# A change to a kernel

A Trainium2 kernel in raw Bass. Each change is traced through the code before it is run; then its result is given, and at the end why.

## The inputs

From the reference program:

~~~python
D_MODEL = 1024
BATCH = 1
SEQ = 1024
DEPTH = 2
GRID_W = 64
CTX_LEN = 256
N_MOD = 6
EPS = 1e-6
ROPE_BASE = 10000.0
QBLK = 128
NEG_INF = -1e30
A_HEADS = 12
A_NOPE = 64
A_ROPE = 32
A_QK = A_NOPE + A_ROPE
A_V = 64
A_Q_LORA = 256
A_KV_LORA = 128
A_IN = A_Q_LORA + A_KV_LORA + A_ROPE
B_GROUPS = 4
B_GDIM = 64
B_WIDTH = B_GROUPS * B_GDIM
EVEN_IN = A_IN + B_WIDTH
EVEN_MIX = A_HEADS * A_V + B_WIDTH
C_HEADS = 12
C_KV_HEADS = 4
C_GROUP = C_HEADS // C_KV_HEADS
C_HDIM = 64
C_WINDOW = 128
C_QW = C_HEADS * C_HDIM
C_KW = C_KV_HEADS * C_HDIM
D_GROUPS = 4
D_GDIM = 64
D_WIDTH = D_GROUPS * D_GDIM
D_WINDOWS = (2, 4, 8, 16)
ODD_IN = C_QW + 2 * C_KW + D_WIDTH
ODD_MIX = C_QW + D_WIDTH
D_FF = 2816
CONV_W = 3
N_EVEN = (DEPTH + 1) // 2
N_ODD = DEPTH // 2
kernel_name = 'hybrid_mla_fnet_swa_pool_dit'
_drawn_inputs = setup_inputs
def setup_inputs(seed: int = 0) -> dict:
    key = jax.random.key(seed)
    ks = iter(jax.random.split(key, 32))
    D = D_MODEL
    def nrm(shape, scale):
        return jax.random.normal(next(ks), shape, jnp.float32) * scale
    def gain(shape):
        return 1.0 + nrm(shape, 0.02)
    return {
        'x': nrm((BATCH, SEQ, D), 1.0),
        'c': nrm((BATCH, D), 1.0),
        'ctx': nrm((BATCH, CTX_LEN, D), 1.0),
        'c_ctx': nrm((D,), 1.0),
        'mod_w': nrm((DEPTH, D, N_MOD * D), 0.5 * D ** -0.5),
        'mod_b': nrm((DEPTH, N_MOD * D), 0.01),
        'norm1_g': gain((DEPTH, D)),
        'norm2_g': gain((DEPTH, D)),
        'mla_w_in': nrm((N_EVEN, D, EVEN_IN), D ** -0.5),
        'mla_cq_g': gain((N_EVEN, A_Q_LORA)),
        'mla_ckv_g': gain((N_EVEN, A_KV_LORA)),
        'mla_w_uq': nrm((N_EVEN, A_Q_LORA, A_HEADS * A_QK), A_Q_LORA ** -0.5),
        'mla_w_ukv': nrm((N_EVEN, A_KV_LORA, A_HEADS * (A_NOPE + A_V)), A_KV_LORA ** -0.5),
        'mla_q_g': gain((N_EVEN, A_QK)),
        'mla_k_g': gain((N_EVEN, A_QK)),
        'fnet_w': nrm((N_EVEN, B_GROUPS, B_GDIM, B_GDIM), B_GDIM ** -0.5),
        'even_w_out': nrm((N_EVEN, EVEN_MIX, D), EVEN_MIX ** -0.5),
        'win_w_in': nrm((N_ODD, D, ODD_IN), D ** -0.5),
        'win_q_g': gain((N_ODD, C_HDIM)),
        'win_k_g': gain((N_ODD, C_HDIM)),
        'win_sink': nrm((N_ODD, C_KV_HEADS, C_GROUP), 0.5),
        'pool_w': nrm((N_ODD, D_GROUPS, D_GDIM, D_GDIM), D_GDIM ** -0.5),
        'pool_scale': 0.5 + nrm((N_ODD, D_WIDTH), 0.1),
        'odd_w_out': nrm((N_ODD, ODD_MIX, D), ODD_MIX ** -0.5),
        'ffn_up': nrm((DEPTH, D, 2 * D_FF), D ** -0.5),
        'ffn_conv_w': nrm((DEPTH, CONV_W, 2 * D_FF), CONV_W ** -0.5),
        'ffn_conv_b': nrm((DEPTH, 2 * D_FF), 0.01),
        'ffn_down': nrm((DEPTH, D_FF, D), D_FF ** -0.5),
    }
def setup_inputs(seed=0):
    import zlib
    import numpy as np
    out = dict(_drawn_inputs(seed))
    spreads = {}
    factors = {'ctx': 3.727,
     'mod_b': 4.363,
     'norm1_g': 8.0,
     'norm2_g': 6.51,
     'mla_cq_g': 8.0,
     'mla_ckv_g': 8.0,
     'mla_q_g': 8.0,
     'mla_k_g': 8.0,
     'win_q_g': 8.0,
     'win_k_g': 8.0,
     'win_sink': 8.0,
     'pool_scale': 4.642,
     'ffn_conv_b': 8.0}
    for name, (base, spread) in spreads.items():
        noise = np.random.default_rng([zlib.crc32(name.encode()), seed]).standard_normal(out[name].shape)
        drawn = base * np.exp(spread * noise) if base else spread * noise
        out[name] = __import__('jax').numpy.asarray(drawn.astype(out[name].dtype))
    for name, factor in factors.items():
        out[name] = (out[name] * factor).astype(out[name].dtype)
    return out
~~~

## The kernel

This version passes the check below. Parts that the changes do not touch are left out, as marked.

~~~python
from contextlib import ExitStack, contextmanager
from itertools import count
import numpy as np
import concourse.bass as bass
from concourse import mybir
F32 = mybir.dt.float32
BF16 = mybir.dt.bfloat16
F32R = mybir.dt.float32r
ALU = mybir.AluOpType
ACT = mybir.ActivationFunctionType
AX_X = mybir.AxisListType.X
ds = bass.ds
P = 128
D = 1024
KT = D // P
SEQ, CTX = 1024, 256
T = SEQ + CTX
# ... lines 18 to 21 left out
BANK = 512
CH = [(0, 512), (512, 1024), (1024, 1280)]
STREAMS = [(0, SEQ, 0), (SEQ, T, 1)]
A_HEADS, A_NOPE, A_ROPE, A_V = 12, 64, 32, 64
A_QK = A_NOPE + A_ROPE
A_SCALE = A_QK ** -0.5
C_HEADS, C_KV, C_HD = 12, 4, 64
C_GROUP = C_HEADS // C_KV
C_SCALE = C_HD ** -0.5
# ... lines 31 to 35 left out
(W_MODB, W_NG, W_CQG, W_CKVG, W_G0, W_G1, W_SINK, W_PS, W_FN, W_PW) = np.cumsum(
    [0, 192, 4 * KT * 2, 2, 1, 2, 2, 12, 2, 256]).tolist()
N_SMALL = W_PW + 256
# ... lines 39 to 72 left out
    rope1 = np.zeros((P, 2, T), np.float32)
# ... lines 74 to 85 left out
    half = np.array([1, 2, 4, 8])
# ... lines 87 to 90 left out
def program(nc, a, out):
    ctx = ExitStack()
    with ctx:
        def sb(name, shape, dt=F32):
            return ctx.enter_context(nc.sbuf_tensor(name, shape, dt))
# ... lines 96 to 103 left out
        X = sb("X", [P, KT, T])
        cst = sb("cst", [P, N_CONST])
        sml = sb("sml", [P, N_SMALL])
# ... lines 107 to 112 left out
        rot1 = sb("rot1", [P, 2, P])
        PS = ctx.enter_context(nc.psum_tensor("PS", [P, 8 * BANK], F32))
# ... lines 115 to 119 left out
        def big(off, *shape):
            assert off + int(np.prod(shape)) <= ARENA, (off, shape, ARENA)
            t = nc.alloc_sbuf_tensor_at(f"part{next(parts)}", [P, *shape], F32, offset=BASE + 4 * off, align_bytes=4)
            return t[(slice(None),) * (1 + len(shape))]
        def place(name, off, *shape):
            assert off + int(np.prod(shape)) <= ARENA, (name, off, ARENA)
            return nc.alloc_sbuf_tensor_at(name, [P, *shape], F32R, offset=BASE + 4 * off)
        def ps(bank, n, rows=slice(0, P)):
            return PS[rows, bank * BANK:bank * BANK + n]
        ident = cst[:, C_IDENT:C_IDENT + P]
        ones = cst[:, C_ONES:C_ONES + P]
        bones = cst[:, C_BONES:C_BONES + P]
# ... lines 132 to 203 left out
                    def high(m):
                        act.wait_ge(s[f"w{m % 2}"], 16 * (m // 2 + 1))
                        if m >= 2:
                            act.wait_ge(s[f"mm{m % 2}"], m // 2)
                        act.activation(Wh[m % 2][:, :, :], W[m % 2], ACT.Copy).then_inc(s[f"high{m % 2}"], 1)
# ... lines 209 to 278 left out
                    def low(m):
                        b = m % 2
                        dve.wait_ge(s[f"high{b}"], m // 2 + 1)
                        dve.tensor_tensor(Wl[b][:, :, :], W[b], Wh[b][:, :, :].bitcast(F32), ALU.subtract)\
                            .then_inc(s[f"low{b}"], 1)
# ... lines 284 to 325 left out
        def split_norm(tag, layer, which, n, uh, ul, lnb, tt1, end=ARENA):
            chunks = [c for c in CH if c[0] < n]
            streams = [x for x in STREAMS if x[0] < n]
            s = {n_: nc.alloc_semaphore(tag + n_) for n_ in ("sq", "sum", "acc", "ln", "rinv", "t", "uh", "ul")}
# ... lines 330 to 386 left out
        def linear(tag, w, rhs, tiles, tokens, woff, take, source=None, norm=None, after=None, reload=False):
# ... lines 388 to 418 left out
                    def high(b, i):
                        act.wait_ge(s[f"w{b}"], 16 * i + 16)
                        act.wait_ge(s[f"mm{b}"], i)
                        act.activation(Wh[b][:, :, :], W[b], ACT.Copy).then_inc(s[f"high{b}"], 1)
# ... lines 423 to 462 left out
                    def low(b, i):
                        dve.wait_ge(s[f"high{b}"], i + 1)
                        dve.tensor_tensor(Wl[b][:, :, :], W[b], Wh[b][:, :, :].bitcast(F32), ALU.subtract)\
                            .then_inc(s[f"low{b}"], 1)
# ... lines 467 to 498 left out
            def take(dve, m, y):
                for lo, hi, v in [x for x in STREAMS if x[0] < tokens]:
                    xs = X[:, ds(m, 1), lo:hi].rearrange("p o n -> p (o n)")
                    op = dve.scalar_tensor_tensor(out=xs, in0=y[:, lo:hi], scalar=moda(layer, which, m, v), in1=xs,
                                                  op0=ALU.mult, op1=ALU.add)
                return op
# ... lines 505 to 509 left out
        def ffn(layer, n, norm, after=None, stored=None):
# ... lines 511 to 514 left out
            with ExitStack() as c2:
# ... lines 516 to 543 left out
                def at_least(eng, name, value):
                    if not (isinstance(value, int) and value <= 0):
                        eng.wait_ge(s[name], value)
# ... lines 547 to 620 left out
                    def high(g, place):
                        g, place = g + place // 4, place % 4
                        q = 4 * g + place
                        act.wait_ge(s[f"w{place % 2}"], 16 * (2 * g + place // 2 + 1))
                        at_least(act, "up", q - 1)
                        act.activation(Wh[place % 2][:, :, :], W[place % 2][:, :, :], ACT.Copy).then_inc(s["hi"], 1)
# ... lines 627 to 672 left out
                def _(dve):
                    def low(g, place):
                        g, place = g + place // 4, place % 4
                        dve.wait_ge(s["hi"], 4 * g + place + 1)
                        dve.tensor_tensor(Wl[place % 2][:, :, :], W[place % 2][:, :, :],
                                          Wh[place % 2][:, :, :].bitcast(F32), ALU.subtract).then_inc(s["lo"], 1)
# ... lines 679 to 696 left out
                    def product(g, t_):
                        dve.wait_ge(s["conv"], 4 * g + 2 * t_ + 2)
                        dve.wait_ge(s["silu"], 2 * g + t_ + 1)
                        at_least(dve, "gl", 2 * g + t_)
                        dve.tensor_tensor(gp[:, :], sg[:, :], cv[:, :], ALU.mult).then_inc(s["mul"], 1)
                        dve.wait_ge(s["gh"], 2 * g + t_ + 1)
                        dve.tensor_tensor(gl[:, t_, :], gp[:, :], gh[:, t_, :].bitcast(F32), ALU.subtract)\
                            .then_inc(s["gl"], 1)
# ... lines 705 to 740 left out
        O_H = O_MIX + KT * T
        O_A = O_H + 6 * T
# ... lines 743 to 747 left out
        H = big(O_H, 6, T)
        def copy_take(dst, tokens):
            def take(dve, m, y):
                return dve.tensor_copy(dst[:, ds(m, 1), :tokens].rearrange("p o n -> p (o n)"), y)
# ... lines 752 to 754 left out
        def latents_and_fourier():
            HALF = SEQ // 2
            o = O_A
            def take(*shape):
                nonlocal o
                v = big(o, *shape)
                o += int(np.prod(shape))
                return v
            sq = take(2, T)
            lnb = take(T)
# ... lines 765 to 778 left out
            with ExitStack() as c2:
# ... lines 780 to 793 left out
                def _(act):
                    act.preload_act_table_set("natural_log_exp_and_others")
                    n = 0
                    for i, (tiles, width, _) in enumerate(parts):
# ... lines 798 to 805 left out
                        act.activation(lnb, PS[:, 3 * i * BANK:3 * i * BANK + T], ACT.Ln, bias=eps[:, 0:1],
                                       scale=1.0 / width).then_inc(s["ln"], 1)
# ... lines 808 to 930 left out
        def heads0():
            o = O_A
            def take(*shape):
                nonlocal o
                v = big(o, *shape)
                o += int(np.prod(shape))
                return v
            qa = [take(T) for _ in range(2)]
            ka = [take(T) for _ in range(2)]
# ... lines 940 to 942 left out
            acc = [Xf[:, n * T:(n + 1) * T] for n in range(2)]
            pr = [Xf[:, 2 * T + n * 2 * BANK:2 * T + (n + 1) * 2 * BANK] for n in range(3)]
            raw = [take(BANK) for _ in range(2)]
            sq = [take(BANK) for _ in range(2)]
            kx = take(T)
            sk = take(T)
            t1 = take(BANK)
            lnb = take(BANK)
            mc = take(26)
            mcb = take(6).bitcast(BF16)
            osb = take(BANK + P)
            rope = H[:, 4:6, :]
            lnr = H[:, 3, :]
            Uf = U[:, :, :].rearrange("p k n -> p (k n)")
            qb = Uf[:, 7800:7800 + T // 2].bitcast(BF16)
            kb = Uf[:, 7800 + T // 2:7800 + T].bitcast(BF16)
            NU = 11
# ... lines 960 to 963 left out
            OB, RB, TB = 3, 4, 6
            NB = [5, 7]
            PB = [RB, TB, RB, TB, RB, RB]
            CO, CS = TB * BANK + CTX, TB * BANK + CTX + P
            with ExitStack() as c2:
# ... lines 969 to 973 left out
                def at_least(eng, name, value):
                    if not (isinstance(value, int) and value <= 0):
                        eng.wait_ge(s[name], value)
# ... lines 977 to 999 left out
                def _(pool):
# ... lines 1001 to 1008 left out
                    def cast(p, w):
                        lo, hi = CH[w % 3]
                        src, dst = (ka[p % 2], kb) if w < 3 else (qa[p % 2], qb)
# ... lines 1012 to 1014 left out
                        pool.tensor_copy(dst[0:A_QK, lo:hi], src[0:A_QK, lo:hi]).then_inc(s["cast"], 1)
# ... lines 1016 to 1175 left out
                def _(act):
                    def project(p, w):
# ... lines 1178 to 1180 left out
                        if w < 3:
                            at_least(act, "out", 6 * p)
                            act.activation(kx[0:64, lo:hi], ps(PB[w], n, slice(0, 64)), ACT.Copy,
                                           scale=sml[0:64, W_G0 + 1:W_G0 + 2]).then_inc(s["rawc"], 1)
                            act.activation(sk[0:64, lo:hi], ps(PB[w], n, slice(0, 64)), ACT.Square).then_inc(s["sq"], 1)
# ... lines 1186 to 1195 left out
                    def inverse(p, w):
# ... lines 1197 to 1200 left out
                        act.activation(lnb[0:96, :n], ps(NB[w % 2], n, slice(0, 96)), ACT.Ln, bias=eps[0:96, 0:1],
                                       scale=1.0 / A_QK).then_inc(s["ln"], 1)
# ... lines 1203 to 1216 left out
                    def exps(h, b, u):
# ... lines 1218 to 1220 left out
                        for i in ((2 * u, 2 * u + 1) if u < 10 else (2 * u,)):
                            act.wait_ge(s["S"], NS * h + i + 1)
                            act.activation(pr[u % 3][:, i % 2 * BANK:i % 2 * BANK + BANK], ps(i % 3, BANK), ACT.Exp,
                                           scale=A_SCALE).then_inc(s["P"], 1)
# ... lines 1225 to 1246 left out
                    act.wait_ge(s["zero"], 1)
                    act.activation(sk[64:96, :], H[0:32, 3, :], ACT.Copy).then_inc(s["kr"], 1)
                    act.wait_ge(s["krm"], 1)
                    act.wait_ge(s["krt"], 1)
                    act.activation(sk[64:96, :], H[0:32, 3, :], ACT.Square).then_inc(s["krs"], 1)
# ... lines 1252 to 1263 left out
                def _(dve):
                    def finish(h, tile, half):
                        dve.wait_ge(s["rs"], h + 1)
                        for n, (lo, w) in enumerate(((0, BANK), (BANK, BANK), (SEQ, P), (SEQ + P, P))):
                            rows_, at = slice(64 * (n % 2), 64 * (n % 2) + 64), BANK * (n // 2)
# ... lines 1269 to 1273 left out
                    def unit(p, b, w):
# ... lines 1275 to 1277 left out
                        norm_ = ps(NB[w % 2], n, slice(0, 96))
                        if w < 3:
                            dve.wait_ge(s["rinv"], 6 * p + w + 1)
# ... lines 1281 to 1284 left out
                        if w == 5:
                            dve.wait_ge(s["rinv"], 6 * p + w + 1)
                            dve.scalar_tensor_tensor(out=qa[b][0:96, lo:hi], in0=x, scalar=g, in1=norm_,
                                                     op0=ALU.mult, op1=ALU.mult).then_inc(s["out"], 1)
                            return
                        v = 2 * p + w - 3
                        dve.wait_ge(s["sq"], 6 * p + w + 1)
                        at_least(dve, "out", 6 * p + w)
                        dve.scalar_tensor_tensor(out=t1[0:96, :n], in0=x, scalar=g,
                                                 in1=rope[0:96, 0, lo:hi], op0=ALU.mult, op1=ALU.mult)\
                            .then_inc(s["t1"], 1)
                        dve.wait_ge(s["nt"], 6 * p + w + 1)
                        T_ = ps(TB, n, slice(0, 96))
                        dve.tensor_tensor(T_, T_, rope[0:96, 1, lo:hi], ALU.mult).then_inc(s["ts"], 1)
                        dve.wait_ge(s["ts"], v + 1)
                        dve.tensor_tensor(t1[0:96, :n], t1[0:96, :n], T_, ALU.add).then_inc(s["ta"], 1)
                        dve.wait_ge(s["ta"], v + 1)
                        dve.wait_ge(s["rinv"], 6 * p + w + 1)
                        dve.tensor_tensor(qa[b][0:96, lo:hi], t1[0:96, :n], norm_, ALU.mult).then_inc(s["out"], 1)
                    def step(kind, n, p, b):
                        if kind == "prep" and n:
                            unit(p, b, n - 1)
                        if kind == "max":
                            for c, (lo, hi) in enumerate(CH if n < 8 else CH[2:] * 2):
                                r = 3 * n + c
                                dve.wait_ge(s["mx"], NM * p + r + 1)
                                if r == 0:
                                    at_least(dve, "mn", p)
                                dve.reduce_max(mc[:, r:r + 1], ps(RB + c, hi - lo), AX_X).then_inc(s["mc"], 1)
                        if kind == "row":
                            dve.wait_ge(s["mc"], NM * p + NM)
# ... lines 1316 to 1318 left out
                            dve.tensor_scalar(mcb[:, 8:10], mc[:, 24:26], -1.0, None, ALU.mult).then_inc(s["mn"], 1)
                    dve.wait_ge(s["tab"], 16)
                    dve.wait_ge(s["kr"], 1)
                    dve.scalar_tensor_tensor(out=kx[64:96, :], in0=sk[64:96, :], scalar=sml[64:96, W_G0 + 1:W_G0 + 2],
                                             in1=rope[64:96, 0, :], op0=ALU.mult, op1=ALU.mult).then_inc(s["krt"], 1)
                    dve.wait_ge(s["krm"], 1)
                    T_ = PS[64:96, RB * BANK:RB * BANK + T]
                    dve.tensor_tensor(T_, T_, rope[64:96, 1, :], ALU.mult).then_inc(s["krp"], 1)
                    dve.wait_ge(s["krt"], 1)
                    dve.wait_ge(s["krp"], 1)
                    dve.tensor_tensor(kx[64:96, :], kx[64:96, :], T_, ALU.add).then_inc(s["krc"], 1)
# ... lines 1330 to 1347 left out
        halves = place("mix0h", 0, KT, T), place("mix0l", O_H, KT, T)
# ... lines 1349 to 1359 left out
        ffn(0, T, norm0, after=norm10)
        recycle()
        MIX1 = big(0, KT, SEQ)
        QK1 = big(O_QK1, KT, T)
# ... lines 1364 to 1367 left out
        def values_and_pooling():
# ... lines 1369 to 1373 left out
            with ExitStack() as c2:
# ... lines 1375 to 1382 left out
                def _(act):
                    act.wait_ge(s["w"], 16)
                    act.activation(wvh[:, :, :], wv, ACT.Copy).then_inc(s["wh"], 1)
                    for t_ in range(10):
                        act.wait_ge(s["v"], t_ + 1)
                        act.activation(V1[:, t_, :, :], ps(t_ % 2, 256).rearrange("p (h d) -> p h d", h=C_KV),
                                       ACT.Copy).then_inc(s["vc"], 1)
# ... lines 1390 to 1407 left out
                def _(dve):
                    dve.wait_ge(s["wh"], 1)
                    dve.tensor_tensor(wvl[:, :, :], wv, wvh[:, :, :].bitcast(F32), ALU.subtract).then_inc(s["wl"], 1)
# ... lines 1411 to 1436 left out
                    for t_ in range(2):
                        dve.wait_ge(s["mm"], t_ + 1)
                        dve.tensor_scalar(MIX1[:, 6 + t_, :], PS[:, (4 + 2 * t_) * BANK:(6 + 2 * t_) * BANK],
                                          sml[:, W_PS + t_:W_PS + t_ + 1], None, ALU.mult).then_inc(s["out"], 1)
        def heads1():
            free = [[KT * SEQ, O_QK1], [O_Z, ARENA]]
            def take(*shape):
# ... lines 1444 to 1465 stand in the diff
            pairs = [[(8, 0, 4), (8, 4, 8)], [(9, 0, 4), (9, 4, 8)]]
            pairs += [[(t, *WIN[t]), (7 - t, *WIN[7 - t])] for t in range(4)]
            NU = len(pairs)
            NA = 9
            JS = [2, 0, 1]
            prods = [(0, 0), (0, 1), (0, 2), (1, 0), (1, 1)]
            NW = len(prods)
            NP_ = NU * C_GROUP
            UPFRONT = -1
            slots = {}
            def at(pair, side, kind, *what):
# ... lines 1477 to 1485 stand in the diff
                at(row, 0, "mn", G, jj)
                at(row, 1, "row", G, jj)
            EARLY = [(0, 0), (0, 1), (1, 0), (1, 1), (2, 0), (2, 1), (3, 0), (4, 0)]
# ... lines 1489 to 1496 stand in the diff
                    else:
                        maxima(G, jj, [(o + r + d, side) for d, side in STEADY], o + r + 5)
            for G in range(C_KV):
                plan(G)
            def steps(pair, side):
                return slots.get((pair, side), [])
# ... lines 1503 to 1509 stand in the diff
                    if value > 0:
                        eng.wait_ge(s[name], value)
                def head(n):
                    return n // C_GROUP, JS[n % C_GROUP]
                def banks(G, w):
# ... lines 1515 to 1549 stand in the diff
                        pool.wait_ge(s["P"], 2 * NU * n + 2 * u + 2)
                        if u == 1:
                            at_least(pool, "bc", n - 1)
                            pool.tensor_tensor(ac.rearrange("p (a b) -> p a b", a=2), pr[0], p, ALU.add)\
                                .then_inc(s["ad"], 1)
                        for c in range(2 if u > 1 else 0):
                            _, q0, q1 = pairs[u][c]
# ... lines 1557 to 1569 left out
                def _(pe):
                    done = {"nt": 0, "row": 0, "spread": 0, "max": 0}
                    def qk(n, u):
                        G, j = head(n)
                        for c, (kt, q0, q1) in enumerate(pairs[u]):
                            i = 2 * NU * n + 2 * u + c
                            w = (q1 - q0) * P
# ... lines 1577 to 1586 stand in the diff
                            mm.then_inc(s["S"], 1)
                    def value(n, u, unit, c, lo, hi, stop):
                        G, _ = head(n)
                        kt, q0, _ = pairs[u][unit]
                        return pe.matmul(ps(OB, BANK, slice(64 * c, 64 * c + 64))[:, (lo - 4 * c) * P:(hi - 4 * c) * P],
                                         V1[:, kt, G, :], pr[u % 3][:, unit, (lo - q0) * P:(hi - q0) * P],
                                         start=(kt == 8), stop=stop)
                    def pv(n, u):
                        pe.wait_ge(s["P"], 2 * NU * n + 2 * u + 2)
# ... lines 1596 to 1604 left out
                    def spread(n):
                        at_least(pe, "out", done["nt"])
                        pe.wait_ge(s["ad"], NA * (n + 1))
                        for c in range(2):
                            pe.matmul(ps(NB, BANK, slice(64 * c, 64 * c + 64)), ones[:, 0:64],
# ... lines 1610 to 1617 stand in the diff
                        t_, c = prods[w]
                        lo, hi = CH[c]
                        q = NW * G + w
                        pe.wait_ge(s["sq"], q + 1)
# ... lines 1622 to 1630 stand in the diff
                        done["max"] += 1
                        at_least(pe, "mc", done["max"] - (2 if (G, jj) == (0, 0) else 1))
                        at_least(pe, "mr", done["row"])
                        rb = max_bank(G, jj, qt)
                        q = qb[JS[jj]][:, qt * P:(qt + 1) * P]
# ... lines 1636 to 1645 left out
                        mm.then_inc(s["mx"], 1)
                    def rows(G, jj):
                        R = C_GROUP * G + jj
                        pe.wait_ge(s["mn"], R + 1)
# ... lines 1650 to 1654 left out
                        mm.then_inc(s["mrow"], 1)
                        done["row"] += 1
                    def side(pair, which):
                        for kind, *what in steps(pair, which):
                            if kind == "nt":
                                norms(*what)
                            elif kind == "max":
# ... lines 1662 to 1671 stand in the diff
                            if u + 1 < NU:
                                qk(n, u + 1)
                            elif n + 1 < C_HEADS:
                                qk(n + 1, 0)
                            if u == 1 and n:
# ... lines 1677 to 1680 left out
                    pe.wait_ge(s["fin"], C_HEADS - 1)
                    spread(C_HEADS - 1)
                @block.scalar
                def _(act):
                    def square(G, w):
                        t_, c = prods[w]
# ... lines 1687 to 1693 stand in the diff
                        m = hi - lo
                        q = NW * G + w
                        act.wait_ge(s["nt"], q + 1)
                        at_least(act, "rinv", q)
                        nb, _ = banks(G, w)
                        act.activation(halved(lnb, m), in_halves(ps(nb, m)), ACT.Ln, bias=eps[:, 0:1],
                                       scale=1.0 / C_HD).then_inc(s["ln"], 1)
# ... lines 1701 to 1718 stand in the diff
                        pair = NU * n + u
                        at_least(act, "PV", pair - 2)
                        m, v = divmod(pair - 3, NU)
                        if pair >= 3:
                            at_least(act, "ad", NA * m + (1 if v < 2 else 2 * v - 1))
                        for c, (_, q0, q1) in enumerate(pairs[u]):
                            i = 2 * pair + c
                            w = (q1 - q0) * P
                            act.wait_ge(s["S"], i + 1)
                            act.activation(pr[u % 3][:, c, :w], ps(i % 3, w), ACT.Exp, scale=C_SCALE)\
                                .then_inc(s["P"], 1)
# ... lines 1730 to 1746 stand in the diff
                    for n in range(C_HEADS):
                        for u in range(NU):
                            if u + 1 < NU:
                                attend(n, u + 1)
                            elif n + 1 < C_HEADS:
# ... lines 1752 to 1759 left out
                def _(dve):
                    def finish(n):
                        G, j = head(n)
                        h = C_GROUP * G + j
                        half = slice(64 * (h % 2), 64 * (h % 2) + 64)
# ... lines 1765 to 1804 stand in the diff
                        if qt == 0:
                            at_least(dve, "mn", C_GROUP * (G - 1) + jj + 1)
                        lo, hi = WIN[qt]
                        rb = max_bank(G, jj, qt)
                        dve.reduce_max(mc[:, m:m + 1], PS[:, rb * BANK + CTX:(rb + 1) * BANK + (hi - lo) * P], AX_X)\
                            .then_inc(s["mc"], 1)
                    def negated(G, jj):
                        h = C_GROUP * G + JS[jj]
                        dve.wait_ge(s["mc"], 24 * G + 8 * (jj + 1))
                        at_least(dve, "mrow", C_GROUP * (G - 1) + jj + 1)
                        dve.tensor_scalar(mcb[:, 8 * jj:8 * jj + 8], mc[:, 8 * jj:8 * jj + 8], s8[:, h:h + 1], -1.0,
# ... lines 1816 to 1825 stand in the diff
                                negated(*what)
                    for x in (*kb, *qb):
                        dve.memset(x[64:P, :], 0.0).then_inc(s["pad"], 1)
# ... lines 1829 to 1835 stand in the diff
                            if u == 2 and n:
                                finish(n - 1)
                            side(NU * n + u, 0)
                            side(NU * n + u, 1)
                    finish(C_HEADS - 1)
# ... lines 1841 to 1849 left out
        halves = place("mix1h", KT * SEQ, KT, SEQ), place("mix1l", 2 * KT * SEQ, KT, SEQ)
# ... lines 1851 to 1854 left out
        ffn(1, SEQ, norm1, stored=sem("stored"))
def kernel(**inputs):
# ... lines 1857 to 1902 left out
    ks = w[:, 768:1024].reshape(D, C_KV, 64)
# ... lines 1904 to 1925 left out
~~~

## The check

Each version is built for the chip and then run in the instruction-level simulator with its race detector on. The run must end, and the outputs must be finite and agree with the reference within bounds. A version can fail by a data race, a semaphore race, a deadlock, NaN or inf, wrong values, a read of memory that it has not written, or a refusal by the build. The simulator fills memory that was never written with NaN and refuses most reads of bytes that still belong to an earlier tile.

## Change 1, to the kernel above

~~~diff
--- before.py
+++ after.py
@@ -1444,22 +1444,24 @@
                 n = int(np.prod(shape))
                 part = next(f for f in free if f[1] - f[0] >= n)
                 part[0] += n
-                return big(part[0] - n, *shape)
-            qa = [[take(SEQ) for _ in range(C_GROUP)] for _ in range(2)]
-            ka = [take(T) for _ in range(2)]
-            pr = [take(2, BANK) for _ in range(3)]
-            osb = take(BANK)
-            acc = [take(SEQ) for _ in range(2)]
-            rope = take(2, T)
-            qb = [take(SEQ // 2).bitcast(BF16) for _ in range(C_GROUP)]
-            kb = [take(T // 2).bitcast(BF16) for _ in range(2)]
-            es = take(SEQ)
-            sq = [take(BANK) for _ in range(2)]
-            lnr = take(BANK)
-            mc = take(C_GROUP * 8)
-            mcb = take(C_GROUP * 4).bitcast(BF16)
-            s8 = take(C_HEADS)
-            t1, lnb = X[:, 0:2, SEQ:T], X[:, 2:4, SEQ:T]
+                return part[0] - n
+            def halves(kind, n, size):
+                return [place(f"h1_{kind}{b}", take(size), size) for b in range(n)]
+            def plain(*shape):
+                return big(take(*shape), *shape)
+            QS = 4
+            qh, ql = halves("qh", QS, SEQ), halves("ql", QS, SEQ)
+            ks, kh = halves("ks", 2, T), halves("kh", 2, T)
+            pr = [plain(2, BANK) for _ in range(3)]
+            acc = [plain(SEQ) for _ in range(2)]
+            rope = [plain(SEQ), MIX1[:, 5, :]]
+            qb = [plain(SEQ // 2).bitcast(BF16) for _ in range(C_GROUP)]
+            kb = [plain(T // 2).bitcast(BF16) for _ in range(2)]
+            mc = plain(C_GROUP * 8)
+            mcb = plain(C_GROUP * 4).bitcast(BF16)
+            s8 = plain(C_HEADS)
+            sq = [QK1[:, 4 * b + 1:4 * b + 4:2, SEQ:T] for b in range(2)]
+            t1, lnb, osb, lnr = [X[:, 2 * b:2 * b + 2, SEQ:T] for b in range(4)]
             OB, RB, NB, TB = 3, 4, 6, 7
             FREE = {1: (0, 1), 2: (2, 3)}
             WIN = [(max(t - 1, 0), min(t + 2, 8)) for t in range(8)]
@@ -1477,9 +1479,16 @@
                 slots.setdefault((max(pair, UPFRONT), side if pair >= 0 else 0), []).append((kind, *what))
             def product(pair, G, w):
                 at(pair - 1, 1 if pair > 1 else 0, "sq", G, w)
+                at(pair - 1, 1 if pair > 1 else 0, "tn", G, w)
                 at(pair, 0, "nt", G, w)
                 at(pair, 1, "ro", G, w)
+                at(pair + 1, 0, "hi", G, w)
                 at(pair + 1, 0, "ca", G, w)
+                at(pair + 1, 1, "lo", G, w)
+            def upfront(n):
+                for kind, w in [("sq", 0), ("nt", 0)] + [(kind, w + d) for w in range(n) for kind, d in (
+                        ("sq", 1), ("tn", 0), ("ro", 0), ("nt", 1), ("hi", 0), ("lo", 0), ("ca", 0)) if w + d < n]:
+                    at(UPFRONT, 0, kind, 0, w)
             def maxima(G, jj, places, row):
                 for t_, (pair, side) in enumerate(places):
                     at(pair, side, "max", G, jj, t_)
@@ -1489,8 +1498,12 @@
             STEADY = [(0, 0), (0, 1), (1, 0), (2, 0), (2, 1), (3, 0), (3, 1), (4, 0)]
             def plan(G):
                 o = NP_ * G
-                for w, r in enumerate((-15, -13, -9, -7, -3)):
-                    product(o + r if G else 1 if w == 4 else UPFRONT - 1, G, w)
+                if G == 0:
+                    upfront(NW - 1)
+                    product(1, G, NW - 1)
+                else:
+                    for w, r in enumerate((-15, -13, -11, -5, -3)):
+                        product(o + r, G, w)
                 for jj, r in enumerate((-8, -2, 4)):
                     if G == 0 and jj < 2:
                         maxima(G, jj, EARLY if jj else [(UPFRONT, 0)] * 8, 4 if jj else UPFRONT)
@@ -1503,7 +1516,7 @@
             with ExitStack() as c2:
                 s = {n: sem("h1_" + n) for n in
                      ("tab", "one", "zero", "pad", "s8", "S", "P", "PV", "sq", "nt", "ln", "rinv",
-                      "t1", "ts", "ta", "out", "cast", "mx", "mc", "mn", "mrow", "mr", "o", "es",
+                      "t1", "ts", "ta", "out", "hi", "lo", "cast", "mx", "mc", "mn", "mrow", "mr", "o", "es",
                       "ad", "bc", "lnr", "rs", "fin")}
                 block = c2.enter_context(nc.Block())
                 def at_least(eng, name, value):
@@ -1515,35 +1528,46 @@
                     return FREE.get(NW * G + w, (NB, TB))
                 def max_bank(G, jj, qt):
                     return 2 if (G, jj) == (0, 0) and qt % 2 else RB
+                def queries(G, j):
+                    return (C_GROUP * G + JS.index(j)) % QS
+                def operands(G, w):
+                    t_, c = prods[w]
+                    b, lo, hi = G % 2, *CH[c]
+                    j = 2 if t_ == 0 else 0
+                    low, high = slice(0, 64), slice(64, P)
+                    out = [] if c == 2 else [(low, qh[queries(G, j)], low, high, ql[queries(G, j)])]
+                    if t_ == 0:
+                        return out + [(high, ks[b], high, None, kh[b])]
+                    return out + [(high, qh[queries(G, 1)], high, low, ql[queries(G, 1)])]
                 def halved(x, m):
                     return x[:, 0:m // CTX, :]
                 def in_halves(x):
                     return x.rearrange("p (a b) -> p a b", b=CTX)
                 @block.sync
                 def _(sp):
-                    sp.dma_start(rope, a["rope1"]).then_inc(s["tab"], 16)
+                    for t_ in range(2):
+                        sp.dma_start(rope[t_], a["rope1"][:, t_, 0:SEQ]).then_inc(s["tab"], 16)
                 @block.gpsimd
                 def _(pool):
                     for b in range(2):
-                        pool.memset(ka[b][64:P, :], 0.0).then_inc(s["zero"], 1)
+                        pool.memset(kh[b][64:P, :].bitcast(F32), 0.0).then_inc(s["zero"], 1)
                         pool.wait_ge(s["zero"], b + 1)
-                        pool.memset(ka[b][64:65, :], 1.0).then_inc(s["one"], 1)
-                    for b in range(2):
-                        for j in JS:
-                            pool.memset(qa[b][j][64:P, :], 0.0).then_inc(s["one"], 1)
+                        pool.memset(kh[b][64:65, :].bitcast(F32), 1.0).then_inc(s["one"], 1)
+                    for x in ql:
+                        pool.memset(x[64:P, :].bitcast(F32), 0.0).then_inc(s["one"], 1)
                     def cast(G, w):
                         b = G % 2
                         t_, c = prods[w]
                         lo, hi = CH[c]
-                        pool.wait_ge(s["out"], NW * G + w + 1)
+                        pool.wait_ge(s["hi"], NW * G + w + 1)
                         at_least(pool, "mx", 24 * (G - 1) + (8 if t_ == 0 else 24))
                         if t_ == 0:
                             if c < 2:
-                                pool.tensor_copy(qb[2][0:64, lo:hi], qa[b][2][0:64, lo:hi])
-                            op = pool.tensor_copy(kb[b][0:64, lo:hi], ka[b][0:64, lo:hi])
+                                pool.tensor_copy(qb[2][0:64, lo:hi], qh[queries(G, 2)][0:64, lo:hi].bitcast(F32))
+                            op = pool.tensor_copy(kb[b][0:64, lo:hi], kh[b][0:64, lo:hi].bitcast(F32))
                         else:
-                            pool.tensor_copy(qb[0][0:64, lo:hi], qa[b][0][0:64, lo:hi])
-                            op = pool.tensor_copy(qb[1][0:64, lo:hi], qa[b][1][0:64, lo:hi])
+                            for j in range(2):
+                                op = pool.tensor_copy(qb[j][0:64, lo:hi], qh[queries(G, j)][0:64, lo:hi].bitcast(F32))
                         op.then_inc(s["cast"], 1)
                     def add(n, u):
                         ac, p = acc[n % 2], pr[u % 3]
@@ -1577,10 +1601,14 @@
                             at_least(pe, "P", i - 2)
                             if u == 0 and c == 0:
                                 pe.wait_ge(s["mr"], n + 1)
+                                pe.wait_ge(s["lo"], NW * G + (3 if j == 2 else NW))
                             ends = [(kt - 1 >= q0 and kt < 8, 0, 0), (kt + 1 < q1 and kt < 8, w - P, 1)]
                             last = [e for e in ends if e[0]]
-                            mm = pe.matmul(ps(i % 3, w), ka[G % 2][:, kt * P:(kt + 1) * P],
-                                           qa[G % 2][j][:, q0 * P:q1 * P], start=True, stop=not last)
+                            q = queries(G, j)
+                            pe.matmul(ps(i % 3, w), ks[G % 2][:, kt * P:(kt + 1) * P], qh[q][:, q0 * P:q1 * P],
+                                      start=True, stop=False)
+                            mm = pe.matmul(ps(i % 3, w), kh[G % 2][:, kt * P:(kt + 1) * P], ql[q][:, q0 * P:q1 * P],
+                                           start=False, stop=not last)
                             for e in last:
                                 mm = pe.matmul(ps(i % 3, w)[:, e[1]:e[1] + P], identb[:, :], maskb[:, e[2], :],
                                                start=False, stop=(e is last[-1]))
@@ -1610,8 +1638,8 @@
                                       acc[n % 2][:, c * BANK:(c + 1) * BANK], start=True, stop=False)
                         pe.wait_ge(s["es"], n + 1)
                         for c in range(2):
-                            mm = pe.matmul(ps(NB, BANK, slice(64 * c, 64 * c + 64)), ones[64:65, 0:64],
-                                           es[64:65, c * BANK:(c + 1) * BANK], start=False, stop=True)
+                            mm = pe.matmul(ps(NB, BANK, slice(64 * c, 64 * c + 64)), ones[96:97, 0:64],
+                                           ql[n % QS][96:97, c * BANK:(c + 1) * BANK].bitcast(F32), start=False, stop=True)
                         mm.then_inc(s["bc"], 1)
                         done["spread"] += 1
                     def norms(G, w):
@@ -1622,9 +1650,12 @@
                         at_least(pe, "out", q if q > 3 else max(q - 2, 0))
                         at_least(pe, "fin", done["spread"])
                         nb, tb = banks(G, w)
-                        pe.matmul(ps(nb, hi - lo), bones, sq[q % 2][:, :hi - lo], start=True, stop=True)
-                        pe.matmul(ps(tb, hi - lo), rot1[:, 1 - t_, :], QK1[:, 2 * G + t_, lo:hi],
-                                  start=True, stop=True).then_inc(s["nt"], 1)
+                        m = hi - lo
+                        mm = pe.matmul(in_halves(ps(nb, m)), bones, halved(sq[q % 2], m), start=True, stop=True)
+                        if c < 2:
+                            mm = pe.matmul(ps(tb, m), rot1[:, 1 - t_, :], QK1[:, 2 * G + t_, lo:hi],
+                                           start=True, stop=True)
+                        mm.then_inc(s["nt"], 1)
                         done["nt"] += 1
                     def maximum(G, jj, qt):
                         pe.wait_ge(s["cast"], NW * G + (3 if jj == 0 else 4 if qt < 4 else 5))
@@ -1662,10 +1693,9 @@
                                 maximum(*what)
                             elif kind == "row":
                                 rows(*what)
-                    pe.wait_ge(s["tab"], 16)
                     pe.wait_ge(s["pad"], 2 + C_GROUP)
                     side(UPFRONT, 0)
-                    pe.wait_ge(s["one"], 2 + 2 * C_GROUP)
+                    pe.wait_ge(s["one"], 2 + QS)
                     qk(0, 0)
                     for n in range(C_HEADS):
                         for u in range(NU):
@@ -1687,7 +1717,7 @@
                         lo, hi = CH[c]
                         q = NW * G + w
                         at_least(act, "nt", q - 1)
-                        act.activation(sq[q % 2][:, :hi - lo], QK1[:, 2 * G + t_, lo:hi], ACT.Square)\
+                        act.activation(halved(sq[q % 2], hi - lo), in_halves(QK1[:, 2 * G + t_, lo:hi]), ACT.Square)\
                             .then_inc(s["sq"], 1)
                     def inverse(G, w):
                         lo, hi = CH[prods[w][1]]
@@ -1701,18 +1731,34 @@
                         act.wait_ge(s["ln"], q + 1)
                         act.activation(in_halves(ps(nb, m)), halved(lnb, m), ACT.Exp, scale=-0.5)\
                             .then_inc(s["rinv"], 1)
+                    def high(G, w):
+                        lo, hi = CH[prods[w][1]]
+                        m = hi - lo
+                        q = NW * G + w
+                        act.wait_ge(s["out"], q + 1)
+                        if q == 0:
+                            act.wait_ge(s["one"], 2 + QS)
+                        at_least(act, "S", 2 * NU * (C_GROUP * G + (-3 if w < 3 else -1)))
+                        for rows_, first, own, other, second in operands(G, w):
+                            x = halved(t1[rows_], m)
+                            act.activation(in_halves(first[own, lo:hi]), x, ACT.Copy)
+                            if other:
+                                op = act.activation(in_halves(first[other, lo:hi]), x, ACT.Copy)
+                            else:
+                                op = act.activation(in_halves(second[0:64, lo:hi]), x, ACT.Copy)
+                        op.then_inc(s["hi"], 1)
                     def row(G, jj):
                         act.wait_ge(s["mrow"], C_GROUP * G + jj + 1)
-                        if (G, jj) == (0, 0):
-                            act.wait_ge(s["one"], 2 + 2 * C_GROUP)
-                        act.activation(qa[G % 2][JS[jj]][64:65, :], PS[64:65, RB * BANK:RB * BANK + SEQ], ACT.Copy)\
-                            .then_inc(s["mr"], 1)
+                        act.activation(ql[(C_GROUP * G + jj) % QS][64:65, :], PS[64:65, RB * BANK:RB * BANK + SEQ],
+                                       ACT.Copy).then_inc(s["mr"], 1)
                     def side(pair, which):
                         for kind, *what in steps(pair, which):
                             if kind == "sq":
                                 square(*what)
                             elif kind == "nt":
                                 inverse(*what)
+                            elif kind == "hi":
+                                high(*what)
                             elif kind == "row":
                                 row(*what)
                     def attend(n, u):
@@ -1730,17 +1776,18 @@
                     def inverse_sum(n):
                         act.wait_ge(s["bc"], n + 1)
                         at_least(act, "rs", n)
-                        act.activation(lnr, ps(NB, BANK), ACT.Ln).then_inc(s["lnr"], 1)
+                        r = in_halves(ps(NB, BANK))
+                        act.activation(lnr, r, ACT.Ln).then_inc(s["lnr"], 1)
                         act.wait_ge(s["lnr"], n + 1)
-                        act.activation(ps(NB, BANK), lnr, ACT.Exp, scale=-1.0).then_inc(s["rs"], 1)
+                        act.activation(r, lnr, ACT.Exp, scale=-1.0).then_inc(s["rs"], 1)
                     def end(n):
                         G, j = head(n)
                         h = C_GROUP * G + j
                         act.wait_ge(s["PV"], NU * (n + 1))
                         at_least(act, "fin", n)
-                        act.activation(osb, ps(OB, BANK), ACT.Copy).then_inc(s["o"], 1)
+                        act.activation(osb, in_halves(ps(OB, BANK)), ACT.Copy).then_inc(s["o"], 1)
                         at_least(act, "bc", n)
-                        act.activation(es[64:65, :], qa[G % 2][j][64:65, :], ACT.Exp, scale=C_SCALE,
+                        act.activation(ql[n % QS][96:97, :], ql[n % QS][64:65, :].bitcast(F32), ACT.Exp, scale=C_SCALE,
                                        bias=sml[64:65, W_SINK + h:W_SINK + h + 1]).then_inc(s["es"], 1)
                     side(UPFRONT, 0)
                     attend(0, 0)
@@ -1765,40 +1812,53 @@
                         dve.wait_ge(s["rs"], n + 1)
                         for c in range(2):
                             rows_ = slice(64 * c, 64 * c + 64)
-                            op = dve.tensor_tensor(MIX1[half, h // 2, c * BANK:(c + 1) * BANK], osb[rows_, :],
-                                                   ps(NB, BANK, rows_), ALU.mult)
+                            op = dve.tensor_tensor(in_halves(MIX1[half, h // 2, c * BANK:(c + 1) * BANK]), osb[rows_],
+                                                   in_halves(ps(NB, BANK, rows_)), ALU.mult)
                         op.then_inc(s["fin"], 1)
                     def turn(G, w):
                         t_, c = prods[w]
                         lo, hi = CH[c]
                         m = hi - lo
-                        at_least(dve, "out", NW * G + w)
+                        if c == 2:
+                            return
+                        at_least(dve, "lo", NW * G + w)
                         dve.scalar_tensor_tensor(out=halved(t1, m), in0=in_halves(QK1[:, 2 * G + t_, lo:hi]),
                                                  scalar=sml[:, W_G1 + 1 - t_:W_G1 + 2 - t_],
-                                                 in1=in_halves(rope[:, 0, lo:hi]), op0=ALU.mult, op1=ALU.mult)\
+                                                 in1=in_halves(rope[0][:, lo:hi]), op0=ALU.mult, op1=ALU.mult)\
                             .then_inc(s["t1"], 1)
                     def rotated(G, w):
-                        b = G % 2
                         t_, c = prods[w]
                         lo, hi = CH[c]
                         m = hi - lo
                         q = NW * G + w
+                        r = (NW - 1) * G + w - (w > 2)
+                        nb, tb = banks(G, w)
+                        norm_ = in_halves(ps(nb, m))
+                        if c == 2:
+                            at_least(dve, "lo", q)
+                            dve.wait_ge(s["rinv"], q + 1)
+                            dve.scalar_tensor_tensor(out=halved(t1, m), in0=in_halves(QK1[:, 2 * G + t_, lo:hi]),
+                                                     scalar=sml[:, W_G1 + 1 - t_:W_G1 + 2 - t_], in1=norm_,
+                                                     op0=ALU.mult, op1=ALU.mult).then_inc(s["out"], 1)
+                            return
                         dve.wait_ge(s["nt"], q + 1)
-                        nb, tb = banks(G, w)
                         T_ = ps(tb, m)
-                        dve.tensor_tensor(T_, T_, rope[:, 1, lo:hi], ALU.mult).then_inc(s["ts"], 1)
-                        dve.wait_ge(s["ts"], q + 1)
-                        dve.wait_ge(s["t1"], q + 1)
+                        dve.tensor_tensor(T_, T_, rope[1][:, lo:hi], ALU.mult).then_inc(s["ts"], 1)
+                        dve.wait_ge(s["ts"], r + 1)
+                        dve.wait_ge(s["t1"], r + 1)
                         dve.tensor_tensor(halved(t1, m), halved(t1, m), in_halves(T_), ALU.add).then_inc(s["ta"], 1)
-                        dve.wait_ge(s["ta"], q + 1)
+                        dve.wait_ge(s["ta"], r + 1)
                         dve.wait_ge(s["rinv"], q + 1)
-                        dsts = [qa[b][2] if c < 2 else None, ka[b]] if t_ == 0 else [qa[b][0], qa[b][1]]
-                        for r, dst in enumerate(dsts):
-                            if dst is not None:
-                                rows_ = slice(64 * r, 64 * r + 64)
-                                op = dve.tensor_tensor(in_halves(dst[0:64, lo:hi]), halved(t1[rows_], m),
-                                                       in_halves(ps(nb, m, rows_)), ALU.mult)
-                        op.then_inc(s["out"], 1)
+                        dve.tensor_tensor(halved(t1, m), halved(t1, m), norm_, ALU.mult).then_inc(s["out"], 1)
+                    def low(G, w):
+                        lo, hi = CH[prods[w][1]]
+                        m = hi - lo
+                        dve.wait_ge(s["hi"], NW * G + w + 1)
+                        for rows_, first, own, other, second in operands(G, w):
+                            out = second[0:64, lo:hi] if other else first[0:64, lo:hi]
+                            op = dve.tensor_tensor(in_halves(out), halved(t1[rows_], m),
+                                                   in_halves(first[own, lo:hi].bitcast(F32)), ALU.subtract)
+                        op.then_inc(s["lo"], 1)
                     def maximum(G, jj, qt):
                         m = 8 * jj + qt
                         dve.wait_ge(s["mx"], 24 * G + m + 1)
@@ -1816,10 +1876,12 @@
                                           ALU.max, ALU.mult).then_inc(s["mn"], 1)
                     def side(pair, which):
                         for kind, *what in steps(pair, which):
-                            if kind == "sq":
+                            if kind == "tn":
                                 turn(*what)
                             elif kind == "ro":
                                 rotated(*what)
+                            elif kind == "lo":
+                                low(*what)
                             elif kind == "max":
                                 maximum(*what)
                             elif kind == "mn":
@@ -1829,7 +1891,7 @@
                     dve.tensor_scalar(s8, sml[:, W_SINK:W_SINK + C_HEADS], 1 / C_SCALE, None, ALU.mult)\
                         .then_inc(s["s8"], 1)
                     dve.wait_ge(s["s8"], 1)
-                    dve.wait_ge(s["tab"], 16)
+                    dve.wait_ge(s["tab"], 32)
                     side(UPFRONT, 0)
                     for n in range(C_HEADS):
                         for u in range(NU):
~~~

### Trace

1. Hunks in order.
 - Allocation: qa, ka and es become F32R arrays qh, ql (4 slots) and ks, kh (2 each). sq moves into QK1's ctx columns, and t1, lnb, osb, lnr into X's. rope[1] moves to MIX1[:,5].
 - Plan: "tn", "hi" and "lo" steps are added, with a new `upfront`. The offsets change from (-15,-13,-9,-7,-3) to (-15,-13,-11,-5,-3).
 - Semaphores hi and lo are added, plus `queries` and `operands`.
 - Pool: memsets of kh and ql, and a cast from qh/kh.
 - PE: `qk` becomes two F32R products, `spread` reads ql row 96, and `norms` skips the rotation for c==2.
 - ACT: `high`, `row`, and `end` into row 96.
 - DVE: `turn`, `rotated`, `low`, and tab 32.

2. Space. Old words: 6144+2560+3072+512+2048+2560+1536+1280+1024+1024+512+48 = 22320. New: 4096+4096+2560+2560+3072+2048+1024+1536+1280+48 = 22320. The total is unchanged. O_QK1 and O_Z are not printed, so the first-fit split cannot be formed.

3. Does the product still equal q·k? For t_==0, `high` writes ks[64:128] and kh[0:64] with rounded k, and `low` writes ks[0:64] with the remainder. qh holds rounded q in both halves. ks·qh gives k_lo·q_hi + k_hi·q_hi; kh·ql adds k_hi·q_lo plus row 64 times 1. Row 96 of ql meets kh row 96, which the pool zeroes. The algebra holds, with only lo·lo dropped.

4. Are the slots free? `queries(G,j)` equals n%4. `high` for w<3 waits S ≥ 12*(3G-3), covering head 3G-4, which last used both the query slot and ks/kh of that parity. For w≥3 it waits 12*(3G-1), covering heads 3G-3 and 3G-2. `row` follows `high` on ACT. `spread(n)` waits es before reading row 96, and `end(n+4)` is held by bc. These reuses are ordered.

5. Counters. t1, ts and ta now count four per G: r = 4G + w - (w>2) gives 0, 1, 3, 4 → 0, 1, 2, 3 at G=0, matching increments that skip w=2. tab gets two 16s and is awaited at 32. PE and ACT both wait one ≥ 6 = 2+QS, and there are 2 + 4 increments. All agree.

6. Operands. `low` subtracts with t1[64:128] against first[64:128], or both at row 0, so the start quadrants match. `rotated` has one PSUM input in each instruction. The K=1 product now starts at partition 96 for both operands; the Trainium skill's tensor engine page lists 0/32/64/96 as row positions. rope[1] in MIX1 row 5 is last read for G=3 before pair 54, while heads 10 and 11 are finished after it.

7. Upfront order. PE: nt0..nt3. ACT: sq0, inv0, sq1, inv1, hi0, sq2, inv2, hi1, sq3, inv3, hi2, hi3. DVE: tn0, ro0, lo0, tn1, ro1, lo1, ro2, lo2, tn3, ro3, lo3. nt1 needs sq=2, issued before inv1. nt3 needs out ≥ 1, from ro0. hi0 needs out 1, and lo0 needs hi 1. No cycle here.

8. Steady placement. Which u does each norm now land on, and does its wait on fin still resolve? NU = 6 and o = 18G, so the old offsets gave u = 3, 5, 3, 5, 3. The new ones give -15→3, -13→5, -11→1, -5→1, -3→3. Two products now fall on u = 1 with n > 0, which never happened before; the G=0 product at pair 1 has n = 0.

9. Pair 7 is G=1, w=2 (18-11), so n=1, u=1. PE runs `qk(1,2)`, then `if u == 1 and n:`. Its body, somewhere in lines 1677 to 1680, is left out. `spread` is otherwise called only after the loop, for the last head, so the n>0 branch is where spread(0) fits. The two `side` calls and `pv` must come after that `if`, because nothing between `for u` and it calls them. So spread(0) sets done["spread"] = 1, and then side(7, 0) runs `norms(1, 2)`.

10. `norms(1,2)` executes `at_least(pe, "fin", done["spread"])`, that is fin ≥ 1, before its matmul increments nt to 8. fin's first increment is `finish(0)` on DVE, under `if u == 2 and n:`, which is pair 8.

11. Can DVE reach pair 8? Its pair 7 comes first, and product(7,1,2) put `at(pair, 1, "ro", G, w)` there: rotated(1,2) with q = 7. The c==2 branch waits `dve.wait_ge(s["rinv"], q + 1)`, rinv ≥ 8. That comes from ACT's `inverse(1,2)`, which begins with `act.wait_ge(s["nt"], q + 1)`, nt ≥ 8, which only norms(1,2) gives. The loop is PE norms → fin 1 → DVE finish(0) → behind rotated(1,2) → rinv 8 → ACT → nt 8 → PE norms.

12. Is there another way out? Could nt 8 or fin 1 come from elsewhere? norms alone increments nt and finish alone increments fin; both run in queue order. The wait value is fixed at build time, and 1 is positive, so it is emitted. Under the old offsets norms at u=3 came after DVE's u=2 finish, so the wait resolved.

13. Repeat check: w=3 at pair o-5 = 13 (n=2, u=1) has the same shape: norms waits fin ≥ 2, while rotated waits nt before finish(1) at pair 14. The fault is structural, not timing.

14. Weighing. Arithmetic, slots and counters are consistent. The partition-96 operand is a smaller risk at build, as is the unseen first-fit split. The cycle at pair 7 holds on every schedule, provided spread(n-1) stands in the left-out `u == 1` body, which the printed shape strongly indicates. The forecast is a hang in head 1, with PE, ACT and DVE waiting on one another.

Verdict before the run: it deadlocks (chance of passing: 10 in 100).

### Result

The version deadlocked.

~~~text
DeadlockException: Deadlock detected!
simulate(): machine quiescent with 18 timeline(s) still parked — deadlock:
  Core 0: PE waits for DVE, DVE waits for PE.
  The program has branches, so an instruction said to be still to come may never run.
  Core 0: PE is stuck at I-8716 (Matmult, kernel.py:1654): h1_fin (Sem154) is 0 and must be >= 1. DVE I-11197 (TensorTensor, kernel.py:1815) would add 1, but comes 4 instructions after I-11191, where DVE is stuck; 11 more instructions would add to it.
  Core 0: DVE is stuck at I-11191 (TensorReduce, kernel.py:1869): h1_mx (Sem143) is 22 and must be >= 23. PE I-8726 (Matmult, kernel.py:1675) would add 1, but comes 7 instructions after I-8716, where PE is stuck; 73 more instructions would add to it.
  Core 0: SP is stuck at I-11569 (EventSemaphore, just before kernel.py:406): barrier_Pool_Activation_PE_DVE_SP_release (Sem97) is 0 and must be >= 1. PL I-11572 (EventSemaphore) would add 4, but comes 191 instructions after I-8115, where PL is stuck; 3 more instructions would add to it.
  Core 0: ACT is stuck at I-10383 (EventSemaphore, just before kernel.py:1729): h1_nt (Sem125) is 7 and must be >= 8. PE I-8716 (Matmult, kernel.py:1654) w
~~~

## Trying a fix

Steps 9 to 13 found this loop: PE waits at norms for h1_fin 1, ACT for h1_nt 8. DVE stops one step before rotated, at maximum (h1_mx 23), also queued behind norms. Offsets -11 and -5 put norms on u = 1; both can be moved past finish.

~~~diff
--- before.py
+++ after.py
@@ -1503,5 +1503,5 @@
                     product(1, G, NW - 1)
                 else:
-                    for w, r in enumerate((-15, -13, -11, -5, -3)):
+                    for w, r in enumerate((-15, -13, -9, -7, -3)):
                         product(o + r, G, w)
                 for jj, r in enumerate((-8, -2, 4)):
~~~

Products now land on u = 3 or 5, after finish at u = 2. The third product's hi falls in pair o-8, where the first maximum needs its cast, but hi depends only on rotated in pair o-9. The fourth's hi, at o-6, needs scores only through o-7. Space and counts are unchanged. Values and races later in the kernel have not yet been exercised and remain the main risk, as do the left-out queue orders. Chance of passing: 80 in 100.

The patched version passed the check.

The run confirms that the hang is gone and no later fault shows; it does not test the offsets one by one, and the patched version was not run on a chip. The patch cures the fault, giving up the change's spacing of two products. "Products now land on u = 3 or 5" is false for G=0: `product(1, G, NW - 1)` stays at u = 1, with n = 0. "hi depends only on rotated" omits `high`'s wait on `S`.

## Why change 1 failed

The rule comes from the code and the message: a queue stuck at a wait issues nothing behind it, and each of two waits here is met only behind the other. Before the change, the offsets, which are used for G > 0, gave only u=3 and u=5, after `finish`.

A chip would hang too (not run): the waits are fixed values that no timing can satisfy, and the Trainium skill's debugging page lists unsatisfiable semaphore waits as a cause of hangs.

The trace in hindsight. Right, and by the real cause. Steps 8 to 10 decided it.

Step 11, "behind rotated(1,2)", names a real obstacle, but DVE stops earlier in slot (7, 1), at `reduce_max`. Step 14, "with PE, ACT and DVE waiting on one another", is false: the message gives PE for DVE and DVE for PE, and ACT only waits for `nt`.

Step 1 is wrong that `t1` and `lnb` move into X's columns: the line it replaces, `t1, lnb = X[:, 0:2, SEQ:T], X[:, 2:4, SEQ:T]`, already had them there, and only `osb` and `lnr` move in. This does not bear on the hang.

Steps 9 and 14 rested on the left-out `u == 1` body. The required value 1 settles that `spread(0)` came first. Step 13's second case, pair 13, was never reached; the patched version moves it to pair 11. Step 14's doubts about partition 96 and first-fit are settled for this check only: the patched version built and passed.

To carry over. When a change moves steps in a hand-made schedule, recompute the slot of each moved step and check, on every engine, that the increment its count-based wait needs does not stand behind a wait that, directly or through other queues, only the moved step or something behind it in its own queue can meet.
